# A change to a kernel

A Trainium2 kernel in Tile. Each change is traced through the code before it is run; then its result is given, and at the end why.

## The inputs

From the reference program:

~~~python
D_MODEL = 1024
BATCH = 1
SEQ = 512
DEPTH = 2
CHUNK = 64
N_META = 16
ROPE_THETA = 10000.0
EPS = 1e-6
A_HEADS = 4
A_DK = 128
A_DV = 128
A_CONV = 4
B_HEADS = 4
B_DH = 128
IDX_HEADS = 8
IDX_DIM = 64
TOPK_MAX = 256
TOPK_DIV = 4
Q_BLOCK = 64
D_FF = 2816
FFN_CONV = 3
A_WIDTH = A_HEADS * A_DV
B_WIDTH = B_HEADS * B_DH
IN_SPLITS = (A_HEADS * A_DK, A_HEADS * A_DK, A_WIDTH, A_WIDTH, A_HEADS, A_HEADS,
             B_WIDTH, B_DH, B_DH, IDX_HEADS * IDX_DIM, IDX_DIM, IDX_HEADS)
IN_COLS = sum(IN_SPLITS)
SPLIT_POINTS = tuple(int(c) for c in np.cumsum(IN_SPLITS)[:-1])
kernel_name = "hybrid_gdn_dsa_convffn_meta"
_drawn_inputs = setup_inputs
def setup_inputs(seed: int = 0) -> dict:
    key = jax.random.key(seed)
    ks = jax.random.split(key, 24)
    L, D = DEPTH, D_MODEL
    f32 = jnp.float32
    def nrm(k, shape, scale):
        return jax.random.normal(k, shape, f32) * scale
    def gain(k, shape):
        return 1.0 + nrm(k, shape, 0.02)
    a_init = jax.random.uniform(ks[5], (L, A_HEADS), f32, 1.0, 16.0)
    dt = jnp.exp(jax.random.uniform(ks[6], (L, A_HEADS), f32, math.log(1e-3), math.log(1e-1)))
    return {
        "x": nrm(ks[0], (BATCH, SEQ, D), 1.0),
        "meta_tokens": nrm(ks[1], (N_META, D), 0.5),
        "norm_mix": gain(ks[2], (L, D)),
        "w_in": nrm(ks[3], (L, D, IN_COLS), D ** -0.5),
        "conv_a": nrm(ks[4], (L, A_CONV, 2 * A_HEADS * A_DK + A_WIDTH), 0.5),
        "a_log": jnp.log(a_init),
        "dt_bias": dt + jnp.log(-jnp.expm1(-dt)),
        "a_out_norm": gain(ks[7], (L, A_DV)),
        "q_norm": gain(ks[8], (L, B_DH)),
        "k_norm": gain(ks[9], (L, B_DH)),
        "kidx_norm": gain(ks[10], (L, IDX_DIM)),
        "w_branch_a": nrm(ks[11], (L, A_WIDTH, D), A_WIDTH ** -0.5),
        "w_branch_b": nrm(ks[12], (L, B_WIDTH, D), B_WIDTH ** -0.5),
        "w_gate": nrm(ks[13], (L, D, 2 * D), D ** -0.5),
        "b_gate": nrm(ks[14], (L, 2 * D), 0.1),
        "w_out": nrm(ks[15], (L, D, D), D ** -0.5),
        "norm_ffn": gain(ks[16], (L, D)),
        "w_up": nrm(ks[17], (L, D, 2 * D_FF), D ** -0.5),
        "conv_ffn": nrm(ks[18], (L, FFN_CONV, D_FF), 0.5),
        "w_down": nrm(ks[19], (L, D_FF, D), D_FF ** -0.5),
    }
def setup_inputs(seed=0):
    import zlib
    import numpy as np
    out = dict(_drawn_inputs(seed))
    spreads = {}
    factors = {'a_out_norm': 5.133,
     'q_norm': 8.0,
     'k_norm': 8.0,
     'kidx_norm': 4.836,
     'b_gate': 2.824,
     'norm_ffn': 2.952}
    for name, (base, spread) in spreads.items():
        noise = np.random.default_rng([zlib.crc32(name.encode()), seed]).standard_normal(out[name].shape)
        drawn = base * np.exp(spread * noise) if base else spread * noise
        out[name] = __import__('jax').numpy.asarray(drawn.astype(out[name].dtype))
    for name, factor in factors.items():
        out[name] = (out[name] * factor).astype(out[name].dtype)
    return out
~~~

## The kernel

This version passes the check below. Parts that the changes do not touch are left out, as marked.

~~~python
import math
from contextlib import ExitStack
import numpy as np
import concourse.bacc as bacc
import concourse.bass as bass
import concourse.tile as tile
from concourse import mybir
from concourse.bass_utils import run_bass_kernel_spmd
F32 = mybir.dt.float32
F32R = mybir.dt.float32r
AF = mybir.ActivationFunctionType
ALU = mybir.AluOpType
PSUM = bass.MemoryType.PSUM
DRAM = bass.MemoryType.DRAM
L, D, T, NM, SEQ = 2, 1024, 528, 16, 512
KT = D // 128
FF = 2816
FT = FF // 128
# ... lines 19 to 28 stand in the diff
C_MK = C_TRI + 192
C_LM = C_MK + 128
C_I64 = C_LM + 384
# ... lines 32 to 39 left out
def _rope(dim):
    e = (np.arange(0, dim, 2, dtype=np.float32) / np.float32(dim)).astype(np.float64)
# ... lines 42 to 50 left out
def _consts():
# ... lines 52 to 76 left out
    e[:, E_SA:E_SA + 320] = _tok(sa).reshape(128, -1)
    e[:, E_CI:E_CI + 160] = _tok(ci).reshape(128, -1)
    e[:, E_SI:E_SI + 160] = _tok(si).reshape(128, -1)
    c[:64, C_M0 + NM + 64:C_M0 + 144] = -BIG
# ... lines 81 to 86 left out
        _trunk(es, tc, nc, a, dbg or (lambda *x: None))
def _trunk(es, tc, nc, a, dump):
    pool = lambda n, b, **k: es.enter_context(tc.tile_pool(name=n, bufs=b, **k))
# ... lines 90 to 102 stand in the diff
            return v
        names = "abcd"[:len(shape) - 1]
# ... lines 105 to 112 stand in the diff
    mneg = cst[:, C_PW:C_PW + 16]
    def cc(o, n):
# ... lines 115 to 130 stand in the diff
            self.x.append(x)
            if k == 0:
                S.activation(self.sq[:, t0:], hk[:, t0:], AF.Square)
            else:
# ... lines 135 to 142 stand in the diff
            for i in range(5):
                o = 0 if i == 0 else NM + 128 * (i - 1)
                PE.matmul(ps[:, i:i + 1], self.sq[:, o:o + 128], ones[:, :1], start=True, stop=True)
            ms = p1.tile([128, 5], F32, tag="ms", name="ms", bufs=2)
# ... lines 147 to 153 stand in the diff
                PE.matmul(o, st[:, i:i + 1].to_broadcast([128, 128]), ident[:, :n], start=True, stop=True)
            S.activation(rb[:, :400], b0, AF.Copy)
            S.activation(rb[:, 400:], b1, AF.Copy)
            self.st, self.rb = st, rb
    def weights(src, n):
        w = pw.tile([128, WC * 128], F32, tag="wst", name="wst", bufs=3)
        nc.sync.dma_start(w[:, :n], src)
        h = pw.tile([128, WC * 128], F32R, tag="wh", name="wh")
        lo = pw.tile([128, WC * 128], F32R, tag="wl", name="wl")
        S.activation(h[:, :n], w[:, :n], AF.Copy)
        V.tensor_tensor(lo[:, :n], w[:, :n], h[:, :n].bitcast(F32), op=sub)
        return h, lo
    def dense(src, kts, rhs, t0, n):
        ps = acc()
# ... lines 168 to 185 stand in the diff
        nonlocal hsrc
        vec = vecs[l]
        last = l == L - 1
        t0, hn = (12, 258) if last else (0, 264)
        X = nm.x
        def vc(o, n=1):
            return vec[:, o:o + n]
        Q = lambda i, shape, dt=F32, name=None: p1.tile(shape, dt, tag=f"Q{i}", name=name or f"Q{i}")
        def tokproj(src, cols, tts, banks):
            for kk in range(KT):
                h, lo = weights(src[:, kk * cols:(kk + 1) * cols], cols)
                for k in range(1):
                    for w, part in ((h, 0), (h, 1), (lo, 0)):
                        for tt, b in zip(tts, banks):
# ... lines 200 to 211 stand in the diff
        ca, sa, ci, si = rt(E_CA, 64), rt(E_SA, 64), rt(E_CI, 32), rt(E_SI, 32)
        et = Q(10, [128, 2112], name="etmp")
        tcq = et[:, 0:640].rearrange("p (t d) -> p t d", t=5)
        tsq = et[:, 640:1280].rearrange("p (t d) -> p t d", t=5)
        gq = lambda h: bc(vc(V_QN + 64 * h, 64)[:, None, :], [128, 5, 64])
        G.tensor_tensor(tcq[:, :, :64], ca, gq(0), op=mul)
        G.tensor_tensor(tcq[:, :, 64:], ca, gq(1), op=mul)
        G.tensor_tensor(tsq[:, :, :64], sa, gq(1), op=mul)
        G.tensor_tensor(tsq[:, :, 64:], sa, gq(0), op=mul)
        vt = p1.tile([128, 5, 128], F32, tag="vt", name="vt")
        kT = p1.tile([128, T], F32, tag="kT", name="kT")
        ikT = p1.tile([128, SEQ], F32, tag="ikT", name="ikT")
        iwt = p1.tile([128, 5, 8], F32, tag="iwt", name="iwt")
# ... lines 225 to 228 left out
        for tt in range(5):
# ... lines 230 to 236 left out
            jk = p2.tile([128, 128], F32, tag="junk", name="junk", bufs=2)
# ... lines 238 to 241 left out
        kr = p1.tile([128, 5, 2], F32, tag="kr", name="kr")
        G.tensor_tensor(kr, ss, mneg[:, :10].rearrange("p (a b) -> p a b", a=5), op=ALU.pow)
        for tt in range(5):
# ... lines 245 to 247 left out
            V.scalar_tensor_tensor(kx, m[:, 80:208], kr[:, tt, 1:2], vc(V_KN, 128), op0=mul, op1=mul)
            h2 = lambda o, n: et[:, o:o + n].rearrange("p (a b) -> p a b", a=2)
            r1, r2 = h2(e0 + 128, 128), h2(e0 + 256, 128)
            kx2 = kx.rearrange("p (a b) -> p a b", a=2)
            V.tensor_tensor(r1, kx2, bc(ca[:, tt][:, None, :], [128, 2, 64]), op=mul)
            V.tensor_tensor(r2, kx2, bc(sa[:, tt][:, None, :], [128, 2, 64]), op=mul)
            ko = h2(e0 + 384, 128)
            V.tensor_tensor(ko[:, 0], r1[:, 0], r2[:, 1], op=sub)
            V.tensor_tensor(ko[:, 1], r1[:, 1], r2[:, 0], op=add)
            pt = sm([128, 128], "kTp")
            PE.transpose(pt, et[:, e0 + 384:e0 + 512], ident)
            if tt == 0:
                S.activation(kT[:, :NM], pt[:, :NM], AF.Copy)
            else:
                S.activation(kT[:, NM + 128 * (tt - 1):NM + 128 * tt], pt, AF.Copy)
            if tt == 0:
                continue
            ix = et[:, e0 + 512:e0 + 576]
            V.scalar_tensor_tensor(ix, m[:, :64], kr[:, tt, 0:1], vc(V_KI, 64), op0=mul, op1=mul)
            ix2 = ix.rearrange("p (a b) -> p a b", a=2)
            q1, q2 = h2(e0 + 576, 64), h2(e0 + 640, 64)
            V.tensor_tensor(q1, ix2, bc(ci[:, tt][:, None, :], [128, 2, 32]), op=mul)
            V.tensor_tensor(q2, ix2, bc(si[:, tt][:, None, :], [128, 2, 32]), op=mul)
            io = et[:, e0 + 704:e0 + 832].rearrange("p (a b c) -> p a b c", a=2, b=2)
            V.tensor_tensor(io[:, :, 0], bc(q1[:, 0][:, None, :], [128, 2, 32]), bc(q2[:, 1][:, None, :], [128, 2, 32]), op=sub)
            V.tensor_tensor(io[:, :, 1], bc(q1[:, 1][:, None, :], [128, 2, 32]), bc(q2[:, 0][:, None, :], [128, 2, 32]), op=add)
            pt = sm([128, 128], "ikTp")
            PE.transpose(pt, et[:, e0 + 704:e0 + 832], ident)
            S.activation(ikT[:, 128 * (tt - 1):128 * tt], pt, AF.Copy)
# ... lines 277 to 283 stand in the diff
        def rope_heads(ps, nh, hd, tcs, tss, name):
            r1, r2 = rq[:, rq_n[0] % 2, 0], rq[:, rq_n[0] % 2, 1]
            rq_n[0] += 1
            f = lambda t: t.rearrange("p (h a d) -> p h a d", h=nh, a=2)
            x, y1, y2 = f(ps), f(r1), f(r2)
            for u in range(2):
                V.tensor_tensor(y1[:, :, u], x[:, :, u], bc(tcs[u][:, None, :], [128, nh, hd]), op=mul)
                V.tensor_tensor(y2[:, :, u], x[:, :, 1 - u], bc(tss[u][:, None, :], [128, nh, hd]), op=mul)
            V.tensor_tensor(y1[:, :, 0], y1[:, :, 0], y2[:, :, 0], op=sub)
            V.tensor_tensor(y1[:, :, 1], y1[:, :, 1], y2[:, :, 1], op=add)
            return r1
        iqTt = Q(5, [128, 3, 4, 128], name="iqT")
        iqT = [iqTt[:, i] for i in range(3)]
        for i in range(1, 4):
            tt = i + 1
            r = rope_heads(ib[i - 1], 8, 32, (ci[:, tt], ci[:, tt]), (si[:, tt], si[:, tt]), "iq")
            pt = sm([128, 4, 128], "iqTp")
            for j in range(4):
# ... lines 302 to 311 stand in the diff
        qss = p1.tile([128, 5, 4], F32, tag="qss", name="qss")
        mq = None
        for tt in tts:
            s = st[:, tt:tt + 1]
            jk = p2.tile([128, 128], F32, tag="junk", name="junk", bufs=2)
            for h in range(4):
                S.activation(jk[:, :128], qb[tt][:, 128 * h:128 * h + 128], AF.Square, scale=s,
                             accum_out=qss[:, tt, h:h + 1])
            V.tensor_scalar(qss[:, tt], qss[:, tt], 1.0 / 128, EPS, op0=mul, op1=add)
            G.tensor_tensor(qs[:, tt], qss[:, tt], mneg[:, :4], op=ALU.pow)
            V.tensor_scalar(qs[:, tt], qs[:, tt], s, 128 ** -0.5, op0=mul, op1=mul)
            r = rope_heads(qb[tt], 4, 64, (tcq[:, tt, :64], tcq[:, tt, 64:]), (tsq[:, tt, :64], tsq[:, tt, 64:]), "bq")
            if tt == 0:
                V.tensor_tensor(r.rearrange("p (h d) -> p h d", h=4), r.rearrange("p (h d) -> p h d", h=4),
                                bc(qs[:, 0, :, None], [128, 4, 128]), op=mul)
            pt = sm([128, 4, 128], "bqTp")
            for j in range(4):
                PE.transpose(pt[:, j], r[:, 128 * j:128 * j + 128], ident)
            if tt == 0:
                mq = p1.tile([128, 4, NM], F32, tag="mq", name="mq")
                S.activation(mq, pt[:, :, :NM], AF.Copy)
            else:
# ... lines 334 to 339 stand in the diff
        w = p1.tile([128, 5, 4], F32, tag="sw", name="sw")
        lw = p1.tile([128, 5, 4], F32, tag="slw", name="slw")
        gt = p1.tile([128, 5, 4], F32, tag="sg", name="sg")
        be = p1.tile([128, 5, 4], F32, tag="sbe", name="sbe")
        V.tensor_tensor(x, ab[:, :, 0:4], bc(vc(V_DT, 4)[:, None, :], [128, 5, 4]), op=add)
        V.scalar_tensor_tensor(ax, x, -1.0, x, op0=mul, op1=mx)
        S.activation(u, ax, AF.Exp, scale=-1.0)
        V.tensor_scalar(w, u, 1.0, None, op0=add)
        S.activation(lw, w, AF.Ln)
        V.tensor_scalar(ax, w, -1.0, None, op0=add)
        V.tensor_tensor(u, u, ax, op=sub)
        V.reciprocal(w, w)
        V.tensor_tensor(u, u, w, op=mul)
        V.tensor_tensor(lw, lw, u, op=add)
        V.scalar_tensor_tensor(lw, x, 0.0, lw, op0=mx, op1=add)
# ... lines 355 to 358 left out
        V.tensor_scalar(be, be, 0.5, 0.5, op0=mul, op1=add)
# ... lines 360 to 362 left out
        for kind, (off, rhs) in enumerate(((E_TRI, gt), (E_TOT, gt), (E_SEL, be))):
# ... lines 364 to 368 left out
        for kind in range(3):
            for hh in range(2):
                r = slice(64 * hh, 64 * hh + 64)
                V.tensor_copy(dk[r, kind, 0], dps[r, kind, 0, 2 * hh:2 * hh + 2])
                V.tensor_copy(dk[r, kind, 1:].rearrange("p (a c) h -> p c a h", c=2),
                              dps[r, kind, 1:3].rearrange("p c (a h) -> p c a h", h=4)[:, :, :, 2 * hh:2 * hh + 2])
        gc, bet = dk[:, 0], dk[:, 2]
        egl = p1.tile([128, 9, 4], F32, tag="egl", name="egl")
        S.activation(egl[:, 0], dps[:, 1, 0, :4], AF.Exp)
        S.activation(egl[:, 1:].rearrange("p (a c) h -> p c a h", c=2),
                     dps[:, 1, 1:3].rearrange("p c (a h) -> p c a h", h=4), AF.Exp)
        ekt = p1.tile([128, 9, 2], F32, tag="ekt", name="ekt")
# ... lines 381 to 424 stand in the diff
        aon = p1.tile([128, 1], F32, tag="aon", name="aon")
        V.tensor_scalar(aon, vc(V_AON), 0.5, None, op0=mul)
        state = [None]
        def gdn(tok, tt, chunks, levels):
            g = len(chunks)
            c0 = chunks[0]
            n = NM if tt == 0 else 64 * g
            gi = grp[0]
            grp[0] += 1
            def part(t, o, names, **k):
                m = int(np.prod(list(k.values())))
                return t[:, o:o + m].rearrange("p (%s) -> p %s" % (names, names), **k)
# ... lines 437 to 459 stand in the diff
            rk, rq = rr[:, 0], rr[:, 1]
            sk = p2.tile([128, g, 2], F32, tag="sk", name="sk")
            V.tensor_tensor(sk, ssq[:, 0], rk, op=mul)
# ... lines 463 to 487 stand in the diff
                r = slice(64 * hh, 64 * hh + 64)
                V.tensor_tensor(d[r], gb[r, :, :, hh], bc(gc[r, c0:c0 + g, :, None], [64, g, 2, 64]), op=sub)
            V.tensor_scalar(E[:, 0], d, -1.0, 0.0, op0=mul, op1=mn)
            V.tensor_scalar(d, d, 0.0, None, op0=mn)
            S.activation(E, E, AF.Exp)
# ... lines 493 to 518 stand in the diff
                        r = slice(64 * hh, 64 * hh + 64)
                        if fin:
                            PE.matmul(p[r, ch], Tm[r, ch], W[r, ch], start=True, stop=True)
                        else:
                            PE.matmul(p[r, ch], W[r, ch], Tm[r, ch], start=True, stop=True)
                if fin:
                    V.tensor_tensor(U, U, p, op=sub)
                else:
                    V.tensor_tensor(Tm, Tm, p, op=sub)
                    V.transpose(U, Tm)
            ub = p2.tile([128, g, 2, 64], F32, tag="ub", name="ub", bufs=2)
            V.tensor_tensor(ub.rearrange("p c h s -> p (c h) s"), U, bc(bpf[:, :, None], [128, 2 * g, 64]), op=mul)
            osb = part(gt9, 1024, "a b c", a=g, b=2, c=128)
            for c in range(g):
                s0 = state[0]
                pa = sm([128, 4, 128], "scan")
                if s0 is not None:
                    for h in range(4):
                        hh, hp = h // 2, h % 2
# ... lines 538 to 571 left out
                for hh in range(2):
                    o = slice(64 - 64 * hh, 128 - 64 * hh)
                    S.activation(osb[o, c], pa[o, 2 * hh:2 * hh + 2], AF.Copy)
            oss = p2.tile([128, g, 2], F32, tag="oss", name="oss")
            for c in range(g):
                for hp in range(2):
                    jk = p2.tile([128, 128], F32, tag="junk", name="junk", bufs=2)
                    S.activation(jk[:, :128], osb[:, c, hp], AF.Square, accum_out=oss[:, c, hp:hp + 1])
# ... lines 580 to 583 left out
            V.tensor_scalar(oss, oss, 1.0 / 128, EPS, op0=mul, op1=add)
            fo = p2.tile([128, g, 2], F32, tag="fo", name="fo")
# ... lines 586 to 592 stand in the diff
            for hh in range(2):
# ... lines 594 to 600 stand in the diff
            gdn(NM + 128 * p, p + 1, [1 + 2 * p, 2 + 2 * p], 5)
        dump(f"oA{l}", oA)
        masks = [cc(C_M0, 144)]
        for i in range(1, 4):
            n = 128 * (i + 1)
            mk = p1.tile([128, NM + n], F32, tag=f"mk{i}", name=f"mk{i}")
            sc = mk[:, NM:]
            for h in range(8):
                r = slice(64 * (h % 2), 64 * (h % 2) + 64)
                ps = sm([128, n], "isc")
                PE.matmul(ps, iqT[i - 1][r, h // 2], ikT[r, :n], start=True, stop=True)
                rl = p2.tile([128, 512], F32, tag="PT", name="rl", bufs=3)
# ... lines 613 to 628 left out
        ps = sm([64, NM], "mlog")
# ... lines 630 to 633 left out
        S.activation(pm, ps, AF.Exp, bias=nb[:, 0:1], accum_out=nb[:, 1:2])
        V.reciprocal(nb[:, 2:3], nb[:, 1:2])
        V.tensor_scalar(pm, pm, nb[:, 2:3], None, op0=mul)
        pt = sm([NM, 64], "mpT")
# ... lines 638 to 640 left out
        po = sm([128, 4, NM], "mo")
        PE.matmul(po, vt[:NM, 0], pts.rearrange("p (h t) -> p h t", h=4), start=True, stop=True)
        S.activation(oB[:, :, :NM], po, AF.Copy)
        for i in range(4):
# ... lines 645 to 650 left out
            for h in range(4):
                for j, (x0, x1) in enumerate(parts):
                    ps = sm([128, x1 - x0], "logit")
                    PE.matmul(ps, bqT[:, i, 128 * h:128 * h + 128], kT[:, x0:x1], start=True, stop=True)
                    V.tensor_tensor_reduce(Pt[:, h, x0:x1], ps, masks[i][:, x0:x1], 1.0, -3e38, op0=add, op1=mx,
                                           accum_out=mxs[:, j, h:h + 1])
# ... lines 657 to 659 left out
            for h in range(4):
                S.activation(Pt[:, h, :n], Pt[:, h, :n], AF.Exp, scale=qs[:, i + 1, h:h + 1], bias=nb[:, h:h + 1],
                             accum_out=sums[:, h:h + 1])
# ... lines 663 to 665 left out
            po = sm([128, 4, 128], "oBT")
            for j in range(i + 2):
                x0, m = (0, NM) if j == 0 else (NM + 128 * (j - 1), 128)
                pt = sm([m, 4, 128], "PTp")
                for h in range(4):
                    PE.transpose(pt[:, h], Pt[:, h, x0:x0 + m], ident)
                pts = p2.tile([128, 4, 128], F32, tag="PT", name="PT", bufs=3)
                if j % 2:
                    S.activation(pts[:m], pt, AF.Copy)
                else:
                    V.tensor_copy(pts[:m], pt)
                PE.matmul(po, vt[:m, j], pts[:m], start=(j == 0), stop=(j == i + 1))
            S.activation(oB[:, :, NM + 128 * i:NM + 128 * i + 128], po, AF.Copy)
        dump(f"oB{l}", oB)
        hb = p1.tile([128, 16], F32, tag="hb", name="hb")
        V.tensor_scalar(hb, vc(V_BG, 16), 0.5, None, op0=mul)
        tg = []
# ... lines 683 to 689 stand in the diff
            nc.gpsimd.dma_start(t[:, t0:], gg[:, t0:])
            tg.append(t)
        def split(o, q0, name):
            hl = [Q(q0 + i, [128, 4, T], F32R, name=name + "hl"[i]) for i in range(2)]
            for h in range(4):
                S.activation(hl[0][:, h, t0:], o[:, h, t0:], AF.Copy)
                V.tensor_tensor(hl[1][:, h, t0:], o[:, h, t0:], hl[0][:, h, t0:].bitcast(F32), op=sub)
            return hl
        def reload(t, tag):
            s = p2.tile([128, T], F32, tag=tag, name=tag, bufs=2 if tag == "gl" else 1)
# ... lines 700 to 702 left out
        oBs = split(oB, 6, "oB")
        for m in range(8):
# ... lines 705 to 711 stand in the diff
        Y = []
        oAs = split(oA, 0, "oA")
        for m in range(8):
            g = reload(tg[m], "gl")
# ... lines 716 to 722 stand in the diff
            x = yt[:, m % 2]
# ... lines 724 to 736 stand in the diff
            nf.feed(m, hk, t0)
            dump(f"h1_{l}_{m}", hk)
        return nf, h1, t0, hn
    def ffn(l, nf, h1, t0, hn):
        vec = vecs[l]
        last = l == L - 1
        X = nf.x
        Yf = []
        for j in range(FT):
            if j % 2 == 0:
                yt = p1.tile([128, 2, 2, T], F32R, tag=f"Q{j // 2}", name=f"F{j // 2}")
            y = yt[:, j % 2]
            ps = dense(a["w_up"][l, 2 * j], KT, lambda k, part: X[k][:, part], t0, hn)
            if j == 0:
                nf.stats(t0)
# ... lines 752 to 758 stand in the diff
            for i in range(1, 3):
                V.scalar_tensor_tensor(cv[:, t0:], cs[:, t0 + i:i + T], vec[:, cw + i:cw + i + 1], cv[:, t0:], op0=mul, op1=add)
            th = p2.tile([128, T], F32, tag="th", name="th", bufs=2)
            S.activation(th[:, t0:], cv[:, t0:], AF.Tanh, scale=0.5)
# ... lines 763 to 780 stand in the diff
                t = dr.tile([128, T], F32, name=f"g{l}_{m}")
                nc.gpsimd.dma_start(t, hk)
                h2.append(t)
# ... lines 784 to 799 stand in the diff
    f = lambda n: np.ascontiguousarray(np.asarray(inputs[n]))
    h0 = np.concatenate([f("meta_tokens"), f("x")[0]], 0).T
    out = {"h0": h0.reshape(KT, 128, T).transpose(1, 0, 2)}
    out["cst"], out["early"] = _consts()
    def ptok(w):
        return w.reshape(L, KT, 128, -1).transpose(0, 2, 1, 3).reshape(L, 128, -1)
    def pfeat(w):
        k, c = w.shape[1], w.shape[2]
        return w.reshape(L, k // 128, 128, c // 128, 128).transpose(0, 3, 2, 1, 4).reshape(L, c // 128, 128, k)
    w = f("w_in")
    out["w_misc"] = ptok(np.concatenate([w[:, :, 3336:3400], w[:, :, 3400:3408], w[:, :, 2048:2056],
# ... lines 811 to 813 left out
    out["w_a"] = pfeat(w[:, :, :2048])
# ... lines 815 to 818 left out
    u = pfeat(f("w_up"))
    out["w_up"] = np.stack([u[:, :FT], u[:, FT:]], 2).reshape(L, 2 * FT, 128, D)
# ... lines 821 to 828 stand in the diff
    vec[:, :, V_AON] = f("a_out_norm")
    for o, n in ((V_QN, "q_norm"), (V_KN, "k_norm"), (V_KI, "kidx_norm"), (V_ALOG, "a_log"), (V_DT, "dt_bias")):
        t = f(n)
        vec[:, :, o:o + t.shape[1]] = t[:, None, :]
    out["vec"] = vec
    return {k: np.ascontiguousarray(v, dtype=np.float32) for k, v in out.items()}
def kernel(**inputs):
    arrays = pack(inputs)
    nc = bacc.Bacc("TRN2", target_bir_lowering=False, num_devices=1)
    a = {k: nc.dram_tensor(k, v.shape, F32, kind="ExternalInput").ap() for k, v in arrays.items()}
    a["out"] = nc.dram_tensor("out", (128, KT, SEQ), F32, kind="ExternalOutput").ap()
# ... lines 840 to 844 left out
~~~

## The check

Each version is built for the chip and then run in the instruction-level simulator with its race detector on. The run must end, and the outputs must be finite and agree with the reference within bounds. A version can fail by a data race, a semaphore race, a deadlock, NaN or inf, wrong values, a read of memory that it has not written, or a refusal by the build. The simulator fills memory that was never written with NaN and refuses most reads of bytes that still belong to an earlier tile. Tile gives a tile its slot at its first write; tiles of one tag take their slots in the order in which the code first writes them, while other ready work may be reordered; a deadlock over slots is found when the kernel is built.

## Change 1, to the kernel above

~~~diff
--- before.py
+++ after.py
@@ -19,10 +19,11 @@
 EPS = 1e-6
 BIG = 1e30
 WC = 4
+NACC, NG = 3, 2
 SEL = -3e38
 INV = -2e38
-V_NMIX, V_NFFN, V_CONVA, V_CONVF, V_BG, V_AON = 0, 8, 16, 64, 130, 146
-V_QN, V_KN, V_KI, V_ALOG, V_DT, V_END = 147, 275, 403, 467, 471, 475
+V_CONVA, V_CONVF, V_BG, V_AON = 0, 48, 114, 130
+V_QN, V_KN, V_KI, V_ALOG, V_DT, V_END = 131, 259, 387, 451, 455, 459
 C_ID = 0
 C_ONE = 128
 C_TRI = 256
@@ -90,13 +91,14 @@
     p1 = pool("p1", 1)
     pw = pool("pw", 2)
     p2 = pool("p2", 2)
-    acc_p = pool("acc", 2, space=PSUM)
-    sm_p = pool("sm", 4, space=PSUM)
+    acc_p = pool("acc", NACC, space=PSUM)
+    g_p = pool("gp", NG, space=PSUM)
+    x_p = pool("xp", 8 - NACC - NG, space=PSUM)
     dr = pool("dr", 1, space=DRAM)
     V, S, G, PE = nc.vector, nc.scalar, nc.gpsimd, nc.tensor
     mul, add, sub, mx, mn = ALU.mult, ALU.add, ALU.subtract, ALU.max, ALU.min
-    def sm(shape, name="sm"):
-        t = sm_p.tile([128, 512], F32, tag="sm", name=name)
+    def sm(shape, name="sm", tag="x"):
+        t = {"x": x_p, "g": g_p, "acc": acc_p}[tag].tile([128, 512], F32, tag=tag, name=name)
         n = int(np.prod(shape[1:]))
         v = t[:shape[0], :n]
         if len(shape) == 2:
@@ -105,8 +107,9 @@
         return v.rearrange("p (%s) -> p %s" % (" ".join(names), " ".join(names)),
                            **{k: s for k, s in zip(names, shape[1:])})
     def acc():
-        return acc_p.tile([128, 2, 512], F32, tag="acc", name="acc")
+        return [acc_p.tile([128, 512], F32, tag="acc", name="acc") for _ in range(2)]
     cst = p1.tile([128, C_END], F32, name="cst")
+    gains = p1.tile([128, 16 * L], F32, name="gains")
     hsrc = [a["h0"][:, k, :] for k in range(KT)]
     ident = cst[:, C_ID:C_ID + 128]
     ones = cst[:, C_ONE:C_ONE + 128]
@@ -115,16 +118,16 @@
         return cst[:, o:o + n]
     vecs = []
     def load_vec(l):
-        v = p1.tile([128, V_END], F32, tag="vec", name=f"vec{l}", bufs=2)
+        v = p1.tile([128, V_END], F32, tag="vec", name=f"vec{l}")
         nc.scalar.dma_start(v, a["vec"][l])
         vecs.append(v)
     class Norm:
-        def __init__(self, l, off, name):
-            self.l, self.off, self.name = l, off, name
+        def __init__(self, l, which):
+            self.off = 16 * l + 8 * which
             self.x = []
             self.sq = p1.tile([128, T], F32, tag="sqacc", name="sqacc")
         def feed(self, k, hk, t0=0):
-            g = vecs[self.l][:, self.off + k:self.off + k + 1]
+            g = gains[:, self.off + k:self.off + k + 1]
             x = p1.tile([128, 2, T], F32R, tag=f"X{k}", name=f"X{k}")
             S.activation(x[:, 0, t0:], hk[:, t0:], AF.Copy, scale=g)
             V.scalar_tensor_tensor(x[:, 1, t0:], hk[:, t0:], g, x[:, 0, t0:].bitcast(F32), op0=mul, op1=sub)
@@ -135,8 +138,8 @@
                 t = p2.tile([128, T], F32, tag="th", name="sqt", bufs=2)
                 S.activation(t[:, t0:], hk[:, t0:], AF.Square)
                 V.tensor_tensor(self.sq[:, t0:], self.sq[:, t0:], t[:, t0:], op=add)
-        def stats(self, t0=0):
-            ps = sm([128, 5], "nps")
+        def stats(self, t0=0, tag="x"):
+            ps = sm([128, 5], "nps", tag)
             st = p1.tile([128, 5], F32, tag="st", name="st", bufs=2)
             if t0:
                 V.memset(self.sq[:, :t0], 1.0)
@@ -147,7 +150,7 @@
             V.tensor_scalar(ms, ps, 1.0 / D, EPS, op0=mul, op1=add)
             G.tensor_tensor(st, ms, mneg[:, :5], op=ALU.pow)
             rb = p1.tile([128, T], F32, tag="rb", name="rb")
-            b0, b1 = sm([128, 400], "rbp"), sm([128, 128], "rbp")
+            b0, b1 = sm([128, 400], "rbp", tag), sm([128, 128], "rbp", tag)
             for i in range(5):
                 n = NM if i == 0 else 128
                 o = b1 if i == 4 else b0[:, 0 if i == 0 else NM + 128 * (i - 1):][:, :n]
@@ -168,18 +171,15 @@
         for k0 in range(0, kts, WC):
             kn = min(WC, kts - k0)
             h, lo = weights(src[:, k0 * 128:(k0 + kn) * 128], kn * 128)
-            for k in range(kn):
-                kk = k0 + k
-                ws = slice(k * 128, k * 128 + 128)
-                for w, part in ((h, 0), (h, 1), (lo, 0)):
-                    x = rhs(kk, part)
-                    for j in range(2):
-                        PE.matmul(ps[:, j, :n], w[:, ws], x[:, t0 + j * n:t0 + (j + 1) * n],
-                                  start=(kk == 0 and w is h and part == 0),
-                                  stop=(kk == kts - 1 and w is lo))
-        return ps[:, :, :n]
-    def v2(ap, t0, n):
-        return ap[:, t0:t0 + 2 * n].rearrange("p (a b) -> p a b", a=2)
+            for j in range(2):
+                for k in range(kn):
+                    kk = k0 + k
+                    ws = slice(k * 128, k * 128 + 128)
+                    for w, part in ((h, 0), (h, 1), (lo, 0)):
+                        x = rhs(kk, part)
+                        PE.matmul(ps[j][:, :n], w[:, ws], x[:, t0 + j * n:t0 + (j + 1) * n],
+                                  start=(kk == 0 and w is h and part == 0), stop=(kk == kts - 1 and w is lo))
+        return [(ps[j][:, :n], slice(t0 + j * n, t0 + (j + 1) * n)) for j in range(2)]
     def bc(ap, shape):
         return ap.to_broadcast(shape)
     def layer(l, nm):
@@ -200,12 +200,47 @@
                             o = 0 if tt == 0 else NM + 128 * (tt - 1)
                             PE.matmul(b, X[kk][:, part, o:o + 128], w[:, k * cols:(k + 1) * cols],
                                       start=(kk == 0 and w is h and part == 0), stop=(kk == KT - 1 and w is lo))
-        a0, a1 = acc(), acc()
-        mb = [sm([128, 336], "misc0")] + [t[:, j, :336] for t in (a0, a1) for j in range(2)]
+        banks = lambda n, m, name: [sm([128, n], f"{name}{i}", "g" if i < NG else "x") for i in range(m)]
+        mb = banks(336, 5, "misc")
         tokproj(a["w_misc"][l], 336, range(5), mb)
-        nm.stats()
+        nm.stats(0, "acc")
         st, rb = nm.st, nm.rb
         dump(f"st{l}", st)
+        kq = [Q(i, [128, 8, 4, 64], name=f"kq{i}") for i in range(2)]
+        va = Q(2, [128, 2, 8, 2, 64], name="va")
+        kq0 = p1.tile([128, 2, 4, 64], F32, tag="kq0", name="kq0")
+        va0 = p1.tile([128, 2, 2, 64], F32, tag="va0", name="va0")
+        G.memset(kq0, 0.0)
+        G.memset(va0, 0.0)
+        za = Q(3, [128, 4, T], name="za")
+        def aproj(h):
+            hh, hp = h // 2, h % 2
+            for kind in range(4):
+                ps = dense(a["w_a"][l, 4 * kind + h], KT, lambda k, part: X[k][:, part], 0, 264)
+                cs = p2.tile([128, T + 3], F32, tag="cs", name="cs", bufs=2)
+                th = p2.tile([128, T], F32, tag="th", name="th", bufs=2)
+                if kind < 3:
+                    G.memset(cs[:, :3], 0.0)
+                for p, t in ps:
+                    V.tensor_tensor(cs[:, 3 + t.start:3 + t.stop], p, rb[:, t], op=mul)
+                if kind < 3:
+                    cv = p2.tile([128, T], F32, tag="cv", name="cv", bufs=2)
+                    cw = V_CONVA + 4 * (4 * kind + h)
+                    S.activation(cv, cs[:, 0:T], AF.Copy, scale=vc(cw))
+                    for i in range(1, 4):
+                        V.scalar_tensor_tensor(cv, cs[:, i:i + T], vc(cw + i), cv, op0=mul, op1=add)
+                else:
+                    cv = cs[:, 3:3 + T]
+                S.activation(th, cv, AF.Tanh, scale=0.5)
+                if kind == 3:
+                    V.scalar_tensor_tensor(za[:, h], th, 1.0, cv, op0=add, op1=mul)
+                else:
+                    d0, d1 = ((kq0[:, hp, 3 - hh], kq[hp][:, :, 3 - hh]), (kq0[:, hp, hh], kq[hp][:, :, hh]),
+                              (va0[:, hp, hh], va[:, hp, :, hh]))[kind]
+                    V.scalar_tensor_tensor(d0[:, :NM], th[:, :NM], 1.0, cv[:, :NM], op0=add, op1=mul)
+                    c8 = lambda t: t[:, NM:].rearrange("p (c t) -> p c t", c=8)
+                    V.scalar_tensor_tensor(d1, c8(th), 1.0, c8(cv), op0=add, op1=mul)
+        aproj(0)
         ec = Q(9, [128, E_END], name="early")
         nc.scalar.dma_start(ec, a["early"])
         rt = lambda o, d: ec[:, o:o + 5 * d].rearrange("p (t d) -> p t d", t=5)
@@ -277,7 +312,7 @@
         dump(f"kT{l}", kT)
         dump(f"ikT{l}", ikT)
         dump(f"vt{l}", vt)
-        ib = [sm([128, 512], f"iq{i}") for i in range(3)]
+        ib = banks(512, 3, "iq")
         tokproj(a["w_iq"][l], 512, (2, 3, 4), ib)
         rq = Q(7, [128, 2, 2, 512], name="rq")
         rq_n = [0]
@@ -302,10 +337,9 @@
                 PE.transpose(pt[:, j], r[:, 128 * j:128 * j + 128], ident)
             S.activation(iqT[i - 1], pt, AF.Copy)
         dump(f"iqT{l}", iqT[0])
-        a0, a1 = acc(), acc()
+        aproj(1)
         tts = range(5)
-        qb = {tt: v for tt, v in zip(range(1, 5), [t[:, j] for t in (a0, a1) for j in range(2)])}
-        qb[0] = sm([128, 512], "bq0")
+        qb = banks(512, 5, "bq")
         tokproj(a["w_bq"][l], 512, tts, [qb[tt] for tt in tts])
         bqT = Q(6, [128, 4, 512], name="bqT")
         qs = p1.tile([128, 5, 4], F32, tag="qs", name="qs")
@@ -334,6 +368,8 @@
                 S.activation(bqT[:, tt - 1].rearrange("p (h t) -> p h t", h=4), pt, AF.Copy)
         dump(f"bqT{l}", bqT)
         dump(f"qs{l}", qs)
+        aproj(2)
+        aproj(3)
         x = p1.tile([128, 5, 4], F32, tag="sx", name="sx")
         ax = p1.tile([128, 5, 4], F32, tag="sax", name="sax")
         u = p1.tile([128, 5, 4], F32, tag="su", name="su")
@@ -381,44 +417,8 @@
         V.tensor_tensor(ekt, dk[:, 1], dk[:, 0], op=sub)
         V.tensor_scalar(ekt, ekt, 0.0, None, op0=mn)
         S.activation(ekt, ekt, AF.Exp)
-        kq = [Q(i, [128, 8, 4, 64], name=f"kq{i}") for i in range(2)]
-        va = Q(2, [128, 2, 8, 2, 64], name="va")
-        kq0 = p1.tile([128, 2, 4, 64], F32, tag="kq0", name="kq0")
-        va0 = p1.tile([128, 2, 2, 64], F32, tag="va0", name="va0")
-        G.memset(kq0, 0.0)
-        G.memset(va0, 0.0)
-        za = Q(3, [128, 4, T], name="za")
-        for h in range(4):
-            hh, hp = h // 2, h % 2
-            for kind in range(4):
-                ps = dense(a["w_a"][l, 4 * kind + h], KT, lambda k, part: X[k][:, part], 0, 264)
-                cs = p2.tile([128, T + 3], F32, tag="cs", name="cs", bufs=2)
-                th = p2.tile([128, T], F32, tag="th", name="th", bufs=2)
-                if kind < 3:
-                    G.memset(cs[:, :3], 0.0)
-                V.tensor_tensor(v2(cs, 3, 264), ps, v2(rb, 0, 264), op=mul)
-                if kind < 3:
-                    cv = p2.tile([128, T], F32, tag="cv", name="cv", bufs=2)
-                    cw = V_CONVA + 4 * (4 * kind + h)
-                    S.activation(cv, cs[:, 0:T], AF.Copy, scale=vc(cw))
-                    for i in range(1, 4):
-                        V.scalar_tensor_tensor(cv, cs[:, i:i + T], vc(cw + i), cv, op0=mul, op1=add)
-                else:
-                    cv = cs[:, 3:3 + T]
-                S.activation(th, cv, AF.Tanh, scale=0.5)
-                if kind == 3:
-                    V.scalar_tensor_tensor(za[:, h], th, 1.0, cv, op0=add, op1=mul)
-                else:
-                    d0, d1 = ((kq0[:, hp, 3 - hh], kq[hp][:, :, 3 - hh]), (kq0[:, hp, hh], kq[hp][:, :, hh]),
-                              (va0[:, hp, hh], va[:, hp, :, hh]))[kind]
-                    V.scalar_tensor_tensor(d0[:, :NM], th[:, :NM], 1.0, cv[:, :NM], op0=add, op1=mul)
-                    c8 = lambda t: t[:, NM:].rearrange("p (c t) -> p c t", c=8)
-                    V.scalar_tensor_tensor(d1, c8(th), 1.0, c8(cv), op0=add, op1=mul)
-        dump(f"kq{l}", kq[0])
-        dump(f"va{l}", va)
-        dump(f"za{l}", za)
-        oA = Q(4, [128, 4, T], name="oA")
-        gt8 = Q(8, [128, 2048], name="gt8")
+        oA = za
+        gt8 = [Q(i, [128, 2048], name=f"gt{i}") for i in (8, 4)]
         gt9 = Q(9, [128, 2048], name="gt9")
         gt10 = Q(10, [128, 2048], name="gt10")
         grp = [0]
@@ -437,23 +437,24 @@
             kqc = lambda c, hp: kq0[:, hp] if tt == 0 else kq[hp][:, c0 - 1 + c]
             vac = lambda c, hp: va0[:, hp] if tt == 0 else va[:, hp, c0 - 1 + c]
             flat = lambda t: t.rearrange("p a b -> p (a b)")
-            pk = sm([128, g, 2, 2, 64], "kkqk")
-            for c in range(g):
-                for hp in range(2):
-                    for hh in range(2):
-                        x = kqc(c, hp)
-                        PE.matmul(pk[64 * hh:64 * hh + 64, c, hp], x[:, hh], x[:, 0::3] if hh == 0 else x[:, 1:3],
-                                  start=True, stop=True)
-            tk, tv, tq = (sm([128, g, 2, 128], nme) for nme in ("tk", "tv", "tq"))
             ssq = p2.tile([128, 2, g, 2], F32, tag="ssq", name="ssq")
-            for c in range(g):
-                for hp in range(2):
-                    PE.transpose(tk[:, c, hp], flat(kqc(c, hp)[:, 0:2]), ident)
-                    PE.transpose(tv[:, c, hp], flat(vac(c, hp)), ident)
-                    PE.transpose(tq[:, c, hp], flat(kqc(c, hp)[:, 2:4]), ident)
-                    jk = p2.tile([128, 128], F32, tag="junk", name="junk", bufs=2)
-                    S.activation(jk[:, :128], tk[:, c, hp], AF.Square, accum_out=ssq[:, 0, c, hp:hp + 1])
-                    S.activation(jk[:, :128], tq[:, c, hp], AF.Square, accum_out=ssq[:, 1, c, hp:hp + 1])
+            def tokens(src, name):
+                t = sm([128, g, 2, 128], name, "g")
+                for c in range(g):
+                    for hp in range(2):
+                        PE.transpose(t[:, c, hp], flat(src(c, hp)), ident)
+                return t
+            def sumsq(t, u):
+                for c in range(g):
+                    for hp in range(2):
+                        jk = p2.tile([128, 128], F32, tag="junk", name="junk", bufs=2)
+                        S.activation(jk, t[:, c, hp], AF.Square, accum_out=ssq[:, u, c, hp:hp + 1])
+            tk = tokens(lambda c, hp: kqc(c, hp)[:, 0:2], "tk")
+            sumsq(tk, 0)
+            kt_ = part(gt8[gi % 2], 1024, "a b c", a=g, b=2, c=128)
+            V.tensor_tensor(kt_, tk, bc(ekt[:, c0:c0 + g, :, None], [128, g, 2, 128]), op=mul)
+            tq = tokens(lambda c, hp: kqc(c, hp)[:, 2:4], "tq")
+            sumsq(tq, 1)
             V.tensor_scalar(ssq, ssq, 0.25, EPS, op0=mul, op1=add)
             rr = p2.tile([128, 2, g, 2], F32, tag="rr", name="rr")
             G.tensor_tensor(rr, ssq, mneg[:, :4 * g].rearrange("p (a b c) -> p a b c", a=2, b=g), op=ALU.pow)
@@ -463,25 +464,31 @@
             bp = p2.tile([128, g, 2], F32, tag="bp", name="bp")
             V.scalar_tensor_tensor(bp, rk, 0.25, rk, op0=mul, op1=mul)
             V.tensor_tensor(bp, bp, bet[:, c0:c0 + g], op=mul)
-            kt_ = part(gt8, 1024, "a b c", a=g, b=2, c=128)
-            V.tensor_tensor(kt_, tk, bc(ekt[:, c0:c0 + g, :, None], [128, g, 2, 128]), op=mul)
-            vv = part(gt8, 1536, "a b c", a=g, b=2, c=128)
+            tv = tokens(vac, "tv")
+            vv = part(gt8[gi % 2], 1536, "a b c", a=g, b=2, c=128)
             V.tensor_tensor(vv, tv, bc(sk[:, :, :, None], [128, g, 2, 128]), op=mul)
             R = part(gt9, 0, "a b c d", a=g, b=2, c=2, d=64)
             for c in range(g):
                 tri = cc(C_TRI + 64 * (0 if tt == 0 else c + 1), 64)
                 G.tensor_tensor(R[:, c], bc(tri[:, None, None, :], [128, 2, 2, 64]),
                                 bc(gt[:, tt].rearrange("p (b a) -> p a b", a=2)[:, :, :, None], [128, 2, 2, 64]), op=mul)
-            gb = sm([128, g, 2, 2, 64], "gb")
+            gb = sm([128, g, 2, 2, 64], "gb", "g")
             PE.matmul(gb, ones, R, start=True, stop=True)
             eg = part(gt9, 512, "a b c d", a=g, b=2, c=2, d=64)
             S.activation(eg, gb, AF.Exp)
-            ks = part(gt8, 0, "a b c d", a=g, b=2, c=4, d=64)
+            ks = part(gt8[gi % 2], 0, "a b c d", a=g, b=2, c=4, d=64)
             for hp in range(2):
                 x = kq0[:, hp:hp + 1] if tt == 0 else kq[hp][:, c0 - 1:c0 - 1 + g]
                 V.tensor_tensor(ks[:, :, hp, 0::3], x[:, :, 0:2], eg[:, :, hp], op=mul)
                 V.tensor_tensor(ks[:, :, hp, 1], x[:, :, 3], eg[:, :, hp, 0], op=mul)
                 V.tensor_tensor(ks[:, :, hp, 2], x[:, :, 2], eg[:, :, hp, 1], op=mul)
+            pk = sm([128, g, 2, 2, 64], "kkqk", "g")
+            for c in range(g):
+                for hp in range(2):
+                    for hh in range(2):
+                        x = kqc(c, hp)
+                        PE.matmul(pk[64 * hh:64 * hh + 64, c, hp], x[:, hh], x[:, 0::3] if hh == 0 else x[:, 1:3],
+                                  start=True, stop=True)
             E = part(gt10, 512 * (gi % 2), "a b c d", a=2, b=g, c=2, d=64)
             d = E[:, 1]
             for hh in range(2):
@@ -493,26 +500,26 @@
             e3 = E.rearrange("p k c h s -> p k (c h) s")
             V.tensor_tensor(e3, e3, bc(cc(C_MK, 128).rearrange("p (k s) -> p k s", k=2)[:, :, None, :], [128, 2, 2 * g, 64]), op=mul)
             V.tensor_tensor(e3, e3, pk.rearrange("p c h k s -> p k (c h) s"), op=mul)
-            M = p2.tile([128, 2 * g, 64], F32, tag="M", name="M", bufs=1)
+            M = part(gt9, 1536 + 256 * (gi % 2), "a b", a=2 * g, b=64)
             bpf = bp.rearrange("p c h -> p (c h)")
             V.tensor_tensor(M, e3[:, 0], bc(bpf[:, :, None], [128, 2 * g, 64]), op=mul)
             lm = lambda i: bc(cc(C_LM + 64 * i, 64)[:, None, :], [128, 2 * g, 64])
-            Tm = p2.tile([128, 2 * g, 64], F32, tag="T", name="T", bufs=1)
+            Tm = p2.tile([128, 2 * g, 64], F32, tag="T", name="T", bufs=2)
             G.tensor_tensor(Tm, M, lm(0), op=mul)
             V.tensor_tensor(Tm, bc(cc(C_I64, 64)[:, None, :], [128, 2 * g, 64]), Tm, op=sub)
-            U = p2.tile([128, 2 * g, 64], F32, tag="U", name="U", bufs=1)
+            U = p2.tile([128, 2 * g, 64], F32, tag="U", name="U", bufs=2)
             V.transpose(U, Tm)
             for lv in range(1, levels + 1):
-                Ml = p2.tile([128, 2 * g, 64], F32, tag="Ml", name="Ml", bufs=1)
+                Ml = p2.tile([128, 2 * g, 64], F32, tag="Ml", name="Ml", bufs=2)
                 G.tensor_tensor(Ml, M, lm(lv), op=mul)
-                p = sm([128, 2 * g, 64], "vps")
+                p = sm([128, 2 * g, 64], "vps", "g")
                 for ch in range(2 * g):
                     for hh in range(2):
                         r = slice(64 * hh, 64 * hh + 64)
                         PE.matmul(p[r, ch], Ml[r, ch], U[r, ch], start=True, stop=True)
-                W = p2.tile([128, 2 * g, 64], F32, tag="W", name="W", bufs=1)
+                W = p2.tile([128, 2 * g, 64], F32, tag="W", name="W", bufs=2)
                 S.activation(W, p, AF.Copy)
-                p = sm([128, 2 * g, 64], "tps")
+                p = sm([128, 2 * g, 64], "tps", "g")
                 fin = lv == levels
                 for ch in range(2 * g):
                     for hh in range(2):
@@ -586,7 +593,7 @@
             G.tensor_tensor(fo, oss, mneg[:, :2 * g].rearrange("p (a b) -> p a b", a=g), op=ALU.pow)
             V.tensor_tensor(fo, fo, fq, op=mul)
             V.tensor_tensor(osb, osb, bc(fo[:, :, :, None], [128, g, 2, 128]), op=mul)
-            po = sm([128, g, 2, 2, 64], "oT")
+            po = sm([128, g, 2, 2, 64], "oT", "g")
             for c in range(g):
                 for hp in range(2):
                     PE.transpose(po[:, c, hp], osb[:, c, hp], ident)
@@ -594,7 +601,7 @@
                 for c in range(g):
                     m = min(n, 64)
                     ts = slice(tok + 64 * c, tok + 64 * c + m)
-                    V.scalar_tensor_tensor(oA[:, 2 * hh:2 * hh + 2, ts], po[:, c, :, 1 - hh, :m], aon,
+                    V.scalar_tensor_tensor(za[:, 2 * hh:2 * hh + 2, ts], po[:, c, :, 1 - hh, :m], aon,
                                            za[:, 2 * hh:2 * hh + 2, ts], op0=mul, op1=mul)
         gdn(0, 0, [0], 3)
         for p in range(4):
@@ -683,7 +690,8 @@
         for m in range(16):
             ps = dense(a["w_gate"][l, m], KT, lambda k, part: X[k][:, part], t0, hn)
             gu = p2.tile([128, T], F32, tag="cv", name="gu", bufs=2)
-            V.tensor_tensor(v2(gu, t0, hn), ps, v2(rb, t0, hn), op=mul)
+            for p, t in ps:
+                V.tensor_tensor(gu[:, t], p, rb[:, t], op=mul)
             gg = p2.tile([128, T], F32, tag="th", name="gg", bufs=2)
             S.activation(gg[:, t0:], gu[:, t0:], AF.Tanh, scale=0.5, bias=hb[:, m:m + 1])
             t = dr.tile([128, T], F32, name=f"tg{l}_{m}")
@@ -705,7 +713,8 @@
             g = reload(tg[8 + m], "gl")
             ps = dense(a["w_br_b"][l, m], 4, lambda k, part: oBs[part][:, k], t0, hn)
             y = p2.tile([128, T], F32, tag="cv", name="yb", bufs=2)
-            V.scalar_tensor_tensor(v2(y, t0, hn), v2(g, t0, hn), 1.0, ps, op0=add, op1=mul)
+            for p, t in ps:
+                V.scalar_tensor_tensor(y[:, t], g[:, t], 1.0, p, op0=add, op1=mul)
             t = dr.tile([128, T], F32, name=f"yb{l}_{m}")
             nc.gpsimd.dma_start(t[:, t0:], y[:, t0:])
             yb.append(t)
@@ -716,7 +725,8 @@
             y2 = reload(yb[m], "yl")
             ps = dense(a["w_br_a"][l, m], 4, lambda k, part: oAs[part][:, k], t0, hn)
             y = p2.tile([128, T], F32, tag="cv", name="ya", bufs=2)
-            V.scalar_tensor_tensor(v2(y, t0, hn), v2(g, t0, hn), 1.0, ps, op0=add, op1=mul)
+            for p, t in ps:
+                V.scalar_tensor_tensor(y[:, t], g[:, t], 1.0, p, op0=add, op1=mul)
             V.tensor_tensor(y[:, t0:], y[:, t0:], y2[:, t0:], op=add)
             if m % 2 == 0:
                 yt = Q((2, 3, 8, 9)[m // 2], [128, 2, 2, T], F32R, name="Y")
@@ -724,13 +734,14 @@
             S.activation(x[:, 0, t0:], y[:, t0:], AF.Copy)
             V.tensor_tensor(x[:, 1, t0:], y[:, t0:], x[:, 0, t0:].bitcast(F32), op=sub)
             Y.append(x)
-        nf = Norm(l, V_NFFN, "ffn")
+        nf = Norm(l, 1)
         h1 = []
         for m in range(8):
             hk = p2.tile([128, T], F32, tag="hk", name="hk", bufs=2)
             nc.gpsimd.dma_start(hk[:, t0:], hsrc[m][:, t0:])
             ps = dense(a["w_out"][l, m], KT, lambda k, part: Y[k][:, part], t0, hn)
-            V.scalar_tensor_tensor(v2(hk, t0, hn), ps, 0.5, v2(hk, t0, hn), op0=mul, op1=add)
+            for p, t in ps:
+                V.scalar_tensor_tensor(hk[:, t], p, 0.5, hk[:, t], op0=mul, op1=add)
             t = dr.tile([128, T], F32, name=f"h{l}_{m}")
             nc.gpsimd.dma_start(t[:, t0:], hk[:, t0:])
             h1.append(t)
@@ -752,7 +763,8 @@
             rb = nf.rb
             cs = p2.tile([128, T + 3], F32, tag="cs", name="cs", bufs=2)
             G.memset(cs[:, t0:t0 + 2], 0.0)
-            V.tensor_tensor(v2(cs, t0 + 2, hn), ps, v2(rb, t0, hn), op=mul)
+            for p, t in ps:
+                V.tensor_tensor(cs[:, 2 + t.start:2 + t.stop], p, rb[:, t], op=mul)
             cv = p2.tile([128, T], F32, tag="cv", name="cv", bufs=2)
             cw = V_CONVF + 3 * j
             S.activation(cv[:, t0:], cs[:, t0:T], AF.Copy, scale=vec[:, cw:cw + 1])
@@ -763,18 +775,20 @@
             V.scalar_tensor_tensor(cv[:, t0:], th[:, t0:], 1.0, cv[:, t0:], op0=add, op1=mul)
             ps = dense(a["w_up"][l, 2 * j + 1], KT, lambda k, part: X[k][:, part], t0, hn)
             uu = p2.tile([128, T], F32, tag="gl", name="uu", bufs=2)
-            V.tensor_tensor(v2(uu, t0, hn), ps, v2(rb, t0, hn), op=mul)
+            for p, t in ps:
+                V.tensor_tensor(uu[:, t], p, rb[:, t], op=mul)
             V.tensor_tensor(uu[:, t0:], uu[:, t0:], cv[:, t0:], op=mul)
             S.activation(y[:, 0, t0:], uu[:, t0:], AF.Copy)
             V.tensor_tensor(y[:, 1, t0:], uu[:, t0:], y[:, 0, t0:].bitcast(F32), op=sub)
             Yf.append(y)
-        nn = None if last else Norm(l + 1, V_NMIX, "mix")
+        nn = None if last else Norm(l + 1, 0)
         h2 = []
         for m in range(8):
             hk = p2.tile([128, T], F32, tag="hk", name="hk", bufs=2)
             nc.gpsimd.dma_start(hk[:, t0:], h1[m][:, t0:])
             ps = dense(a["w_down"][l, m], FT, lambda k, part: Yf[k][:, part], t0, hn)
-            V.scalar_tensor_tensor(v2(hk, t0, hn), ps, 0.5, v2(hk, t0, hn), op0=mul, op1=add)
+            for p, t in ps:
+                V.scalar_tensor_tensor(hk[:, t], p, 0.5, hk[:, t], op0=mul, op1=add)
             if last:
                 nc.gpsimd.dma_start(a["out"][:, m], hk[:, NM:])
             else:
@@ -784,16 +798,17 @@
                 nn.feed(m, hk)
                 dump(f"h2_{l}_{m}", hk)
         return nn, h2
+    nc.scalar.dma_start(gains, a["gains"])
     nc.scalar.dma_start(cst, a["cst"])
     load_vec(0)
-    nm = Norm(0, V_NMIX, "mix")
+    nm = Norm(0, 0)
     for k in range(KT):
         hk = p2.tile([128, T], F32, tag="hk", name="hk", bufs=2)
         nc.sync.dma_start(hk, hsrc[k])
         nm.feed(k, hk)
     for l in range(L):
-        if l + 1 < L:
-            load_vec(l + 1)
+        if l:
+            load_vec(l)
         nf, h1, t0, hn = layer(l, nm)
         nm, hsrc = ffn(l, nf, h1, t0, hn)
 def pack(inputs):
@@ -821,8 +836,7 @@
     out["w_down"] = pfeat(f("w_down"))
     vec = np.zeros((L, 128, V_END), np.float32)
     fm = lambda t: t.reshape(L, -1, 128).transpose(0, 2, 1)
-    vec[:, :, V_NMIX:V_NMIX + 8] = fm(f("norm_mix"))
-    vec[:, :, V_NFFN:V_NFFN + 8] = fm(f("norm_ffn"))
+    out["gains"] = np.stack([fm(f("norm_mix")), fm(f("norm_ffn"))], 1).transpose(2, 0, 1, 3).reshape(128, 16 * L)
     vec[:, :, V_CONVA:V_CONVA + 48] = f("conv_a").reshape(L, 4, 12, 128).transpose(0, 3, 2, 1).reshape(L, 128, 48)
     vec[:, :, V_CONVF:V_CONVF + 66] = f("conv_ffn").reshape(L, 3, FT, 128).transpose(0, 3, 2, 1).reshape(L, 128, 66)
     vec[:, :, V_BG:V_BG + 16] = fm(f("b_gate"))
~~~

### Trace

**Step 1. The diff, hunk by hunk.**
- Constants: `NACC, NG = 3, 2`; the two norm gains leave `vec`, and every `V_*` offset drops by 16.
- PSUM pools: `acc` goes from 2 slots of two banks to 3 of one bank, `gp` has 2, `xp` has `8 - NACC - NG` = 3. `sm` takes a tag, default `"x"`; `acc()` returns two one-bank tiles.
- `gains` [128, 32] is added; `vec` drops to one slot; `Norm` reads `gains`.
- `stats` takes a tag.
- `dense` runs j outside k and returns (bank, slice) pairs; `v2` goes.
- `banks`: the first 2 tiles go to `g`, the rest to `x`. It is used for misc (5), iq (3) and bq (5).
- `aproj(h)` moves earlier: h=0 after stats, h=1 before bq, h=2 and 3 after it.
- `oA = za`; `gt8` becomes a pair on Q8 and Q4.
- `gdn`: one-bank token tiles on `g`, `pk` later, M inside `gt9`, T/U/Ml/W with two slots, `oT` on `g`.
- Consumers of `dense` loop over the two halves.
- `gains` DMA; `load_vec(l)` at the layer start; `pack` builds `gains`.

**Step 2. Offsets and gains.** `V_CONVA` is 0 with 48 columns, `V_CONVF` 48 with 66 up to 114, `V_BG` 114 with 16 up to 130, `V_AON` 130, `V_QN` 131, then 128, 128, 64, 4 and 4 up to 459. These agree with `V_END`. The gains are stacked to (L, 2, 128, 8) and transposed to (128, L, 2, 8), so column 16l + 8·which + k matches `self.off + k`. `nc.scalar.dma_start(gains, a["gains"])` is written before the first `feed`. This closes.

**Step 3. One slot of `vec`.** The layer 1 load waits for the readers of layer 0's `vec`. Its last ones are the FFN convolution, before `w_down`, and none of them depends on the new tile. `load_vec(1)` is written after `ffn(0)`. No cycle.

**Step 4. `dense` with three banks.** For kts = 8, chunk 0 writes `ps[0]` for k 0..3, then `ps[1]`; chunk 1 continues both, and for `w_down` (22) there are six chunks. Each accumulator has a bank to itself, with start only at kk == 0 with h, part 0. The Trainium skill's PSUM page says a `first_mm` clears the bits of a whole bank in the quadrants written; the two halves being in separate banks, neither clears the other's. The next call needs two of three slots, and the earlier halves are released by vector reads that wait on nothing later. Widths: 264 + 264 = 528, and 12 + 516 = 528. This closes.

**Step 5. Stats on `acc`.** The tiles `ps`, `b0`, `b1` take 3 slots. `ps` is read by `ms`, and the two broadcasts are copied out by ScalarE. In the FFN the default is `x`, with three slots and two `acc` halves pending. No cycle.

**Step 6. Misc banks.** `mb[0..1]` sit on `g`, `mb[2..4]` on all three `x` slots. Then `pt = sm([128, 128], "kTp")` asks for `x`. Are `mb[2..4]` evacuated before that? `m` is set in lines 230 to 247, partly left out; if the first loop copies to SBUF they are free, and if `m` is the PSUM tile they are not. This place is left undecided.

**Step 7. The iq banks.** `ib[0..1]` are on `g`, `ib[2]` on `x`. `iqTp` has the other two `x` slots, so the transposes proceed and `rope_heads(ib[2])` eventually runs. This closes.

**Step 8. The bq banks.** `qb = banks(512, 5, "bq")`: i = 0, 1 go to `g`; i = 2, 3, 4 go to `x`. `tokproj` writes all five through k-tile 7, so all three `x` slots belong to `qb[2]`, `qb[3]`, `qb[4]`. The readers of each are the Squares in its own loop trip and `rope_heads(qb[tt], ...)`, which reads the PSUM directly through `x = f(ps)`. There is no earlier copy.

Inside trip tt comes `pt = sm([128, 4, 128], "bqTp")`, with the default tag `x`. By hand: `rq_n` is 3 after iq.
- tt=0: rope reads `qb[0]`, writes `rq[:, 1, 0]`. `PE.transpose(pt[:, j], r[...], ident)` needs an `x` slot: none is free.
- tt=1: rope reads `qb[1]`, writes `rq[:, 0, 0]`. Its `pt` also needs `x`, and is first written after the one of tt=0.
- tt=2: rope would read `qb[2]`, but its first instruction `V.tensor_tensor(y1[:, :, u], x[:, :, u], ...)` overwrites `rq[:, 1, 0]`, which the four transposes of tt=0 have still to read.

Can the scheduler get past that? The overwrite must follow those transposes, and they need a slot. A slot frees only after rope has read `qb[2]`, `qb[3]` or `qb[4]`. Rope of tt=3 writes `rq[:, 0, 0]`, after the transposes of tt=1, which also need a slot. Rope of tt=4 writes `rq[:, 1, 0]`, after those of tt=2. All three holders are behind the transposes.

Could the two freed `g` slots help? `qb[0]` and `qb[1]` do free them, but `bqTp` is tagged `x` in another pool. In the previous code the five tiles used one `sm` slot and four banks of `acc`, leaving three `sm` slots for `bqTp`. The new placement removes that room. The cycle is closed: pt(0) → slot of `qb[2]` → rope(2) → transposes of pt(0).

**Step 9. `aproj` buffers.** `kq`, `va`, `za` use Q0 to Q3; et uses Q10, iqT Q5, rq Q7, bqT Q6. The printed tags do not collide. `rb` is written by the stats before h=0. The memsets precede the writes of `kq0`. This closes.

**Step 10. `gdn`.** `tk` is read by `sumsq` and `kt_` before `tq` and `tv` rotate; `gb` and `pk` fill the two `g` slots and both are consumed by `d` and `e3` before `vps`. M lies at 1536 + 256·(gi % 2) of `gt9`, clear of osb (1024 to 1536). The in-place update reads and writes the same `za` slice in one elementwise instruction, and `split(oA, 0, ...)` follows it. SBUF growth is small: four more 1 KiB slots, M's 1 KiB gone, about 1.8 KiB of `vec` returned; the total cannot be formed from the printed lines.

**Step 11. Weighing.** The certain fault is step 8: in layer 0 the bq loop wants an `x` bank while all three are held by tiles whose readers wait for that loop's own transposes. Step 6 may be the same kind, earlier, and leads to the same class. Since slots are assigned at build time, the forecast is that the build finds a deadlock over slots.

Verdict before the run: it deadlocks (chance of passing: 5 in 100).

### Result

The version deadlocked.

~~~text
DeadlockException: Deadlock detected!
Tile kq0_11102 (needed by I-11104, InstMemset from kernel.py::213) is waiting for a slot of tag 'kq0' (without tag= or offset=, a tile's tag is its name) of pool 'p1' (bufs=1); all of that tag's slots are held by kq0_340.
Tile vec1_10904 (needed by I-10905, InstDMACopy from kernel.py::122) is waiting for a slot of tag 'vec' of pool 'p1' (bufs=1); all of that tag's slots are held by vec0_79.
Tile hk_5872 (needed by I-5873, InstDMACopy from kernel.py::741) is waiting for a slot of tag 'hk' (without tag= or offset=, a tile's tag is its name) of pool 'p2' (bufs=2); all of that tag's slots are held by hk_5726, hk_5798.
Tile gt9_2136 (needed by I-2168, InstTensorTensor from kernel.py::473) is waiting for a slot of tag 'Q9' of pool 'p1' (bufs=1); all of that tag's slots are held by early_638.
Tile bqTp_1408 (needed by I-1409, InstMatmult from kernel.py::363) is waiting for a slot of tag 'x' of pool 'xp' (bufs=3); all of that tag's slots are held by bq2_1219, bq3_1220, bq4_1221.
Tile cs_6682 (needed by I-6683, InstMemset from kernel.py::765) is waiting for a slot of tag 'cs' (without tag= or offset=, a tile's tag is its name) of pool 'p2' (bufs=2); all of that tag's slots are held by cs_6399, cs_6540.
Tile gl_5141 (needed by I-5142, InstDMACopy from kernel.py::708) is waiting for a slot of tag 'gl' (without tag= or offset=, a tile's tag is its name) of pool 'p2' (bufs=2); all of that tag's slots are held by gl_5063, gl_5102.
Tile wh_5147 (needed by I-5149, InstActivation from kernel.py::166) is waiting for a slot of tag 'wh' (without tag= or offset=, a tile's tag is its name) of pool 'pw' (bufs=2); all of that tag's slots are held by wh_5069, wh_5108.
Tile wst_5262 (needed by I-5263, InstDMACopy from kernel.py::163) is waiting for a slot of tag 'wst' (without tag= or offset=, a tile's tag is its name) of pool 'pw' (bufs=3); all of that tag's slots are held by wst_5145, wst_5184, wst_5223.
[cut]
~~~

## Trying a fix

Step 8 found this fault: the message's bqTp_1408 waits for tag 'x' of pool 'xp' (bufs=3), held by bq2_1219, bq3_1220 and bq4_1221. Tag "g" suits it: bq0 and bq1 release those slots without needing any bqTp.

~~~diff
--- before.py
+++ after.py
@@ -359,5 +359,5 @@
                 V.tensor_tensor(r.rearrange("p (h d) -> p h d", h=4), r.rearrange("p (h d) -> p h d", h=4),
                                 bc(qs[:, 0, :, None], [128, 4, 128]), op=mul)
-            pt = sm([128, 4, 128], "bqTp")
+            pt = sm([128, 4, 128], "bqTp", "g")
             for j in range(4):
                 PE.transpose(pt[:, j], r[:, 128 * j:128 * j + 128], ident)
~~~

The first two bqTp tiles take the slots of qb[0] and qb[1], so rope for tt=2 can overwrite rq; later ones follow the ScalarE copies. The PSUM total stays at eight banks. The iq loop keeps two free x slots. The remaining risk is a hidden second fault: the scan's left-out lines must live with three x slots, and the SBUF total is not printed in full. A pass is likely. Chance of passing: 83 in 100.

The patched version passed the check.

The pass confirms that `"g"` cures the fault and that no second one stood behind it for the check, though the patched version was not run on a chip. The left-out scan lines can live with three `x` slots. What it gives up: at most two `bqTp` tiles are live at once, and `gdn`'s first tiles queue behind them on `g`. The tag `"acc"`, with three slots, is another candidate.

## Why change 1 failed

By the code and the check's rules, a tile waits for a slot of its own tag, so free `g` banks cannot serve a tile on `x`, and a tile may not wait for a slot whose holders are released only by work behind that tile. Before the change, four of the five bq tiles lay in `acc`, and the one in `sm` left three of its four slots for the loop's transposes.

On a chip. The build stops while the instructions are being ordered, so no program exists and nothing reaches a chip.

The trace in hindsight. Step 8 decided it, and the message names the tile and the three holders that it predicted. Step 6 rested on left-out lines between 230 and 247, and step 11's "may be the same kind, earlier" was a guess built on it. The result settles that doubt: `kTp`, `ikTp` and `iqTp` precede the bq tiles on tag `x`, and the bq tiles got their slots, so the misc and iq banks had already drained. The same order confirms step 7. The build of the failing version stopped with the `gt9` of step 10's `gdn` region still waiting for its slot, so that result does not test those closures; the patched version, which leaves those lines alone, got through them.

To carry over. When accumulators and the scratch tiles of their evacuation loop are put on one tag, count the slots left while all accumulators are live. Then check whether anything, here the two-deep staging buffer `rq`, makes releasing those accumulators depend on the scratch tile.
